# A change to a kernel

A Trainium2 kernel in raw Bass. Each change is traced through the code before it is run; then its result is given, and at the end why.

## The inputs

From the reference program:

~~~python
D_MODEL = 1024
BATCH = 1
SEQ = 256
DEPTH = 2
DEC_BATCH = 8
DEC_SEQ = 1
PAST_LEN = 2048
PAGE_SIZE = 128
GDN_HEADS = 4
GDN_DK = 128
GDN_DV = 128
GDN_CONV = 4
MLA_HEADS = 8
MLA_Q_LORA = 256
MLA_KV_LORA = 128
MLA_NOPE = 64
MLA_ROPE = 32
MLA_VDIM = 64
ROPE_BASE = 10000.0
ATTN_BLOCK = 128
ML_HEADS = 4
ML_DK = 64
ML_DV = 128
CHUNK = 64
D_FF = 2816
FFN_CONV = 3
NORM_EPS = 1e-6
GDN_QK = GDN_HEADS * GDN_DK
GDN_V = GDN_HEADS * GDN_DV
GDN_QKV = 2 * GDN_QK + GDN_V
MLA_QHEAD = MLA_NOPE + MLA_ROPE
MLA_V = MLA_HEADS * MLA_VDIM
MLA_SCALE = MLA_QHEAD ** -0.5
ML_QK = ML_HEADS * ML_DK
ML_V = ML_HEADS * ML_DV
ML_QKV = 2 * ML_QK + ML_V
IN_SIZES = (GDN_QKV, GDN_HEADS, GDN_HEADS, GDN_V, MLA_Q_LORA, MLA_KV_LORA, MLA_ROPE, ML_QKV, ML_HEADS, ML_HEADS, ML_V, 3 * D_MODEL)
IN_WIDTH = sum(IN_SIZES)
kernel_name = 'hybrid_gdn_mla_mlstm_convffn_step'
~~~

The reference program's inputs, by name, type and shape:

~~~text
x_prompt: float32 [1, 256, 1024]
x_sample: float32 [8, 1, 1024]
cache_kv_latent: float32 [2, 160, 128, 128]
cache_k_rope: float32 [2, 160, 128, 32]
state_gdn_conv: float32 [2, 8, 3, 1536]
state_gdn_S: float32 [2, 8, 4, 128, 128]
state_mlstm_C: float32 [2, 8, 4, 64, 128]
state_mlstm_n: float32 [2, 8, 4, 64]
state_mlstm_m: float32 [2, 8, 4]
state_ffn_conv: float32 [2, 8, 2, 2816]
page_table: int32 [8, 16]
norm1_g: float32 [2, 1024]
w_in: float32 [2, 1024, 7088]
gdn_conv_w: float32 [2, 4, 1536]
gdn_A_log: float32 [2, 4]
gdn_dt_bias: float32 [2, 4]
gdn_norm_g: float32 [2, 128]
mla_q_norm_g: float32 [2, 256]
mla_w_uq: float32 [2, 256, 768]
mla_kv_norm_g: float32 [2, 128]
mla_w_uk: float32 [2, 128, 512]
mla_w_uv: float32 [2, 128, 512]
ml_b_i: float32 [2, 4]
ml_b_f: float32 [2, 4]
ml_norm_g: float32 [2, 128]
w_branch_a: float32 [2, 512, 1024]
w_branch_b: float32 [2, 512, 1024]
w_branch_c: float32 [2, 512, 1024]
w_out: float32 [2, 1024, 1024]
norm2_g: float32 [2, 1024]
ffn_w_up: float32 [2, 1024, 5632]
ffn_conv_w: float32 [2, 3, 2816]
ffn_conv_b: float32 [2, 2816]
ffn_w_down: float32 [2, 2816, 1024]
final_norm_g: float32 [1024]
~~~

## The kernel

This version passes the check below. Parts that the changes do not touch are left out, as marked.

~~~python
from contextlib import ExitStack
import numpy as np
import concourse.bass as bass
from concourse import mybir
F32 = mybir.dt.float32
I32 = mybir.dt.int32
U32 = mybir.dt.uint32
ALU = mybir.AluOpType
ACT = mybir.ActivationFunctionType
AX_X = mybir.AxisListType.X
P = 128
D, KT = 1024, 8
L = 2
TP, NB = 256, 8
TT = TP + NB
# ... lines 16 to 18 left out
FFC = 22
# ... lines 20 to 23 left out
EPS = 1e-6
# ... lines 25 to 28 left out
SLOTS = 8
N_IN = 33
UNITS = N_IN + 24 + 12 + 8 + 2 * FFC + FFC
C_ID, C_ONE, C_INC, C_LVL = 0, 128, 256, 384
# ... lines 33 to 36 left out
SB = 19
Q_N1, Q_N2, Q_CW = 0, 8, 16
Q_GN, Q_QN, Q_KN, Q_MN = 64, 65, 67, 68
Q_FW, Q_FB, Q_NF = 69, 135, 157
Q_ROW = 165
N_PAR = 169
# ... lines 43 to 61 left out
LAST_PIECE = [k + 1 == len(PIECES) or PIECES[k + 1] != e for k, e in enumerate(PIECES)]
# ... lines 63 to 67 left out
def schedule():
    s, piece = [], [0]
    def add(name, n=1, reader="A", first=0):
        s.extend((name, i, reader) for i in range(first, first + n))
    def half(n):
        for _ in range(n):
            name, i, _, reader = PIECES[piece[0]]
            if LAST_PIECE[piece[0]]:
                s.append((name, i, reader))
            piece[0] += 1
# ... lines 78 to 84 left out
    for j in LAST_LEVELS:
# ... lines 86 to 91 left out
            add("kvT"); add("vvT", 1, "V")
# ... lines 93 to 99 stand in the diff
    s.extend(("bcN", i, "V") for i in (2, 3, 4, 5, 1, 0)); half(2)
    add("mkvT"); add("mvvT", 1, "V"); half(2)
# ... lines 102 to 130 left out
def turn_banks():
    first_page = {("ltr", 0): ("ss", 0), ("ltr", 16): ("ss", 1)}
    early = {e[0] for e in EARLY}
    bank_of, before, user, turn, held, mixed = {}, {}, {}, {8: -1, 6: -1, 2: -1}, set(), False
    for name, i, _ in SCHED:
        mixed = name == "l2" or mixed and name != "wb"
        for e in ([first_page[name, i]] if (name, i) in first_page else []) + [(name, i)]:
# ... lines 138 to 141 left out
            first, n = (0, 8) if not mixed else (6, 2) if name in early else (0, 6)
# ... lines 143 to 151 left out
SIGNALS = dict(
    branch_c=8, c_decayed=1, c_loaded=32, conv=12, conv_state=1, conv_tanh=12, decay_exp=1,
    decay_masked=1, diag_set=3, ffn_conv=22, ffn_sconv=2, ffn_stanh=2, ffn_tail=22, ffn_tanh=22, ffn_zeros=1, fh_loaded=16,
    hidden=2, hidden_norm=16, norm_raw=16, norm_square=16, norm_sum=14, hist_loaded=16, key_copied=2, key_turned=8, **{f"lat_in{n}": 32 for n in range(8)},
# ... lines 156 to 162 stand in the diff
    st_kr=16, st_m=16, st_pc=32, st_ps=16, st_sc=128, st_sn=32, st_sa=64, st_sb=64, scores_packed=2, solve_clear=1, v_diag=1, z_tanh=4,
# ... lines 164 to 166 left out
        self.arena, self.at, self.end = arena, at, end
# ... lines 168 to 175 left out
def build(nc, a):
    with ExitStack() as ctx:
        arena = ctx.enter_context(nc.sbuf_tensor("arena", [P, ARENA], F32))
        idx_raw = ctx.enter_context(nc.sbuf_tensor("idx_raw", [P, NB], I32))
        page_row = ctx.enter_context(nc.sbuf_tensor("page_row", [P, NB], U32))
        banks = ctx.enter_context(nc.psum_tensor("banks", [P, 8, 512], F32))
        fix = Region(arena, 0, ARENA)
        x = fix.take3(KT, TT)
        hn = fix.take3(KT, TT)
        ring = fix.take(SLOTS * 1024)
        const = fix.take(N_CONST)
        par = fix.take(N_PAR)
        same_wide = fix.take(152)
        prow = fix.take(4)
        pick, eighth = fix.take(40), fix.take(8)
# ... lines 191 to 210 left out
        ident = const[:, C_ID:C_ID + 128]
        ones = const[:, C_ONE:C_ONE + 128]
# ... lines 213 to 229 left out
        S = r.take3(NS, 128)
# ... lines 231 to 233 left out
        vd = scr[:, 0:1024].rearrange("p (n v) -> p n v", n=8)
        kvt = scr[:, 1024:1152]
# ... lines 236 to 244 left out
        raw, rms, nsum = l2sq, arena[:, a0 + 8 * TT:a0 + 9 * TT], arena[:, a0 + 9 * TT:a0 + 10 * TT]
        nsquare = arena[:, a0 + 10 * TT:a0 + 12 * TT].rearrange("p (k n) -> p k n", k=2)
# ... lines 247 to 253 left out
        cols = r.take(48)
# ... lines 255 to 260 left out
        kwpad, mvpad = r.take3(2, 32), r.take3(2, 32)
# ... lines 262 to 282 left out
        ckn, cqn = ckv, cq
# ... lines 284 to 290 stand in the diff
        ctxs = r.take3(8, 8)
# ... lines 292 to 312 left out
        krt, pp = r.take3(2, 512), r.take(512)
# ... lines 314 to 323 left out
        ends.append(r.at)
        assert max(ends) <= ARENA
        def sem(name):
            return ctx.enter_context(nc.semaphore(name))
        w_landed = [sem(f"w_landed{i}") for i in range(SLOTS)]
# ... lines 329 to 338 stand in the diff
        const_in, masks_in, idx_ready = sem("const_in"), sem("masks_in"), sem("idx_ready")
        x_in = [sem(f"x_in{i}") for i in range(4)]
        first_rows = sem("first_rows")
        blocks_set, picks_set, picks_zero = sem("blocks_set"), sem("picks_set"), sem("picks_zero")
# ... lines 343 to 348 stand in the diff
        given = {n: 0 for n in SIGNALS}
        NOUT = len(SCHED)
        def at(l, name, k):
            return signal[name], l * SIGNALS[name] + k
        def up(name, n=1):
            given[name] += n
            return signal[name], n
        def out(l, name, i=0):
            return out_ready, l * NOUT + WHERE[name, i] + 1
# ... lines 358 to 361 left out
        def read(name, i=0):
            reader, k = RANK[name, i]
            assert reads[reader] == k, (name, i, READS[reader][reads[reader]])
            reads[reader] += 1
# ... lines 366 to 371 stand in the diff
        def heads(ap, n):
# ... lines 373 to 386 left out
        def _(sp):
            units = a["weights"]
# ... lines 389 to 409 stand in the diff
                order, tile = [0], [0]
                def open_bank(name, i, *operands):
                    last = {}
                    for group in (BEFORE[name, i],) * (BEFORE[name, i] is not None) + operands:
# ... lines 414 to 428 left out
                def weights(dst, rhs, k, start=True, stop=True, needs=()):
                    for j in range(k):
                        if j < len(needs) and needs[j]:
# ... lines 432 to 438 stand in the diff
                                              start=(start and j == 0), stop=(stop and j == k - 1))
                        if part == 0:
                            assert j < k - 1
                            mm.then_inc(w_started, 1)
                        tile[0] += 1
                    return mm
                def key_weights(b, rhs, start, stop):
                    for j in range(4):
                        unit, part = divmod(l * UNITS * 8 + tile[0], 8)
                        slot = unit % SLOTS
                        if part == 0:
                            pe.wait_ge(w_landed[slot], landed[unit])
                        at_ = slot * 1024 + part * 128
# ... lines 452 to 454 left out
                        if part == 0:
                            mm.then_inc(w_started, 1)
# ... lines 457 to 462 left out
                def plain():
                    pe.sem_inc(spare["pe"], 1)
                piece, early = [0], [None]
                def half(n):
                    for _ in range(n):
                        k = piece[0]
                        name, i, parts, _ = PIECES[k]
                        first = k == 0 or LAST_PIECE[k - 1]
                        if (name, i) == ("wa", 0):
                            pe.wait_ge(*evac(l, "bcN", 5))
                        if (name, i) == ("wc", 0):
                            pe.wait_ge(*evac(l, "bcK", 3))
                        if first:
                            early[0] = open_bank(name, i)
                        rhs = oa if name == "wa" else oc if name == "wc" else hn if first else hn[:, 4:8, :]
                        if (name, i) == ("pa", 1):
                            mm = key_weights(early[0], rhs, first, LAST_PIECE[k])
                        else:
                            mm = weights(early[0][:, 0:TT], rhs, 4, first, LAST_PIECE[k])
                        if LAST_PIECE[k]:
                            in_order(name, i)
                            mm.then_inc(out_ready, 1)
                        piece[0] += 1
                def total(name, k):
# ... lines 487 to 520 left out
                def spread(name, h, row, first=0, last=TT):
# ... lines 522 to 677 left out
                for c_ in range(NCH):
                    b = claim("mqk", c_)
                    for h in range(NH):
                        mm = nc.tensor.matmul(b[:, h * P:(h + 1) * P], mk[:, h // 2, c_ * P:(c_ + 1) * P],
                                              mq[:, h, c_ * P:(c_ + 1) * P], start=True, stop=True)
# ... lines 683 to 689 stand in the diff
                    mm = nc.tensor.matmul(b[:, h * P:(h + 1) * P], vt[:, h, 0:P], pt[:, h, :], start=True, stop=True)
                mm.then_inc(out_ready, 1)
                b = claim("mc1", 0, ("mkT", 1))
# ... lines 693 to 698 left out
                def outer(j):
                    part, h = divmod(j, 4)
# ... lines 701 to 732 left out
                for i in (2, 3, 4, 5, 1, 0):
                    b = claim("bcN", i)
                    s, r_ = (32 * (i - 2), 0) if i >= 2 else (32 * (1 - i), 1)
                    nc.tensor.matmul(b[:, 0:TT], ident[s:s + 2, s + r_:s + r_ + 1].to_broadcast((2, P)), nrow[s:s + 2],
                                     start=True, stop=True).then_inc(out_ready, 1)
                half(2)
# ... lines 739 to 754 stand in the diff
                for n in range(NB):
                    for h in range(NH):
                        mm = nc.tensor.matmul(b[32 * h:32 * h + 32, 0:P], windows[:, h, 32 * n:32 * n + 32], C[:, 8 * (h // 2) + n, :],
                                              start=(n == 0), stop=(n == NB - 1), skip_group_check=True)
# ... lines 759 to 819 left out
                def values(g):
# ... lines 821 to 828 left out
                    for i in (2 * g, 2 * g + 1):
                        b = claim("pv", i, ("ptT", 3 * g + 2), ("uv", 1))
                        part = [slice(64 * j, 64 * j + 64) for j in range(2)]
# ... lines 832 to 836 left out
                        for j in range(2):
                            mm = nc.tensor.matmul(b[part[j], P:TP], v[j][1], ptt[:, 6 * i + 3 * j + 2, :], start=False, stop=True,
                                                  skip_group_check=True)
# ... lines 840 to 859 left out
                def pages(n):
                    g, s_ = divmod(n, 4)
                    pe.wait_ge(*at(l, f"lat_in{n}", 32))
                    if s_ == 0:
                        sb = open_bank("ss", g)
                    else:
                        sb = bank("ss", g)
                    for i in range(4):
                        b = claim("ltr", 4 * n + i)
                        for q in range(4):
                            r_ = 4 * i + q
                            mm = nc.tensor.transpose(b[:, q * P:(q + 1) * P], lat[n][:, r_ * P:(r_ + 1) * P], ident)
                        mm.then_inc(out_ready, 1)
                    half(1)
                    pe.wait_ge(*evac(l, "ltr", 4 * n + 2))
                    pe.wait_ge(*evac(l, "ltr", 4 * n + 3))
                    pe.wait_ge(*at(l, "key_turned", n + 1))
# ... lines 877 to 885 stand in the diff
                    else:
                        mm.then_inc(*up("page_scored"))
                def top(g):
                    pe.wait_ge(*at(l, "page_max", g + 1))
                    b = claim("mxT", g)
                    plain()
                    nc.tensor.transpose(b[0:1, 0:P], rmax[:, g:g + 1], ident).then_inc(out_ready, 1)
# ... lines 893 to 896 left out
                def turned(g):
                    if g:
                        half(1)
                    pe.wait_ge(*at(l, "page_sums", g + 1))
# ... lines 901 to 903 left out
                def context(g):
                    pe.wait_ge(*at(l, "powers_turned", g + 1))
# ... lines 906 to 944 left out
                for h in range(MH):
                    t, s_ = divmod(h, 2)
# ... lines 947 to 953 left out
                project("fg", 0, raw, needs=each("norm_raw", 8))
                total("n2", 14)
                project("fu", 0, raw)
                for j in range(1, FFC):
                    project("fg", j, hn, needs=each("hidden_norm", 8) if j == 1 else ())
                    project("fu", j, hn)
# ... lines 960 to 967 stand in the diff
            def preload():
                A(warm, ones[0:1, 0:1], ACT.Sqrt, scale=1.0 / D, bias=EPS)
            def load_par(l):
# ... lines 971 to 977 stand in the diff
                if k % 2 == 0:
                    act.wait_ge(x_in[k // 2], 16)
# ... lines 980 to 982 left out
            for l in range(L):
                reads["A"] = 0
                link, close = stepper(act, "act", l)
                def copy(dst, src, scale=1.0):
                    return A(dst, src, ACT.Copy, scale=scale)
                piece = [0]
                def half(n):
                    for _ in range(n):
                        name, i, _, reader = PIECES[piece[0]]
                        piece[0] += 1
                        if not LAST_PIECE[piece[0] - 1] or reader == "V":
                            continue
                        b = bank(name, i)
                        act.wait_ge(*out(l, name, i))
                        if name == "pm" and i < 2:
                            copy(mq[0:64, 2 * i, :], b[0:64, 0:TT])
                            last = copy(mq[64:128, 2 * i + 1, :], b[64:128, 0:TT])
                        elif name == "pm" and i < 4:
                            last = copy(mk[:, i - 2, :], b[:, 0:TT], 0.125)
                        elif name == "pm" and i < 8:
                            last = copy(mv[:, i - 4, :], b[:, 0:TT])
                        elif name == "pm":
                            last = A(mo[:, i - 8, :], b[:, 0:TT], ACT.Tanh, scale=0.5)
                        elif name == "pa" and i == 0:
                            last = copy(ckv, b[:, 0:TT])
                        elif name == "pa":
                            last = copy(cq[:, i - 2, :], b[:, 0:TT])
                        elif name == "ga":
                            last = A(mg[:, i, :], b[:, 0:TT], ACT.Tanh, scale=0.5)
                        else:
                            if name == "gb":
                                act.wait_ge(*at(l, "branch_c", i + 1))
                            last = A(gx[:, i, :], b[:, 0:TT], ACT.Tanh, scale=0.5)
                        last.then_inc(*read(name, i))
# ... lines 1017 to 1023 stand in the diff
                        copy(ci[:, j, 27:27 + TT], bank("pq", j)[:, 0:TT]).then_inc(*read("pq", j))
                    if j >= 2:
# ... lines 1026 to 1030 left out
                        A(thr[:, (j - 2) % 3, 0:TP], cvr[:, (j - 2) % 3, 0:TP], ACT.Tanh, scale=0.5).then_inc(*up("conv_tanh"))
                    if j == 2:
                        act.wait_ge(*out(l, "pG", BETA))
                        A(rows[:, R_B, :], bank("pG", BETA)[:, 0:TT], ACT.Tanh, scale=0.5).then_inc(*read("pG", BETA))
                    if j == 3:
                        act.wait_ge(*evac(l, "pG", FORGET))
                        link(A(rt[:, 2:4, :], rt[:, 0:2, :], ACT.Abs))
                        A(rt[:, 2:4, :], rt[:, 2:4, :], ACT.Exp, scale=-1.0).then_inc(*up("row_e"))
                        A(ea, prow[:, 0:1], ACT.Exp).then_inc(*up("row_ea"))
# ... lines 1040 to 1124 left out
                for c_ in range(NCH):
                    act.wait_ge(*out(l, "mkT", c_))
                    for h in range(NH):
                        k = (c_ * 6 + 5) * 4 + h
                        last = copy(kw[:, 4 * c_ + h, :], bank("mkT", c_)[:, h * 64:(h + 1) * 64], cols[:, k:k + 1])
                    last.then_inc(*read("mkT", c_))
                for c_ in range(NCH):
                    act.wait_ge(*out(l, "mvT", c_))
# ... lines 1133 to 1139 stand in the diff
                pair = bank("mc1")[:, 0:258].rearrange("p (t n) -> p t n", t=2)
                copy(c1, pair).then_inc(*read("mc1"))
                half(2)
                act.wait_ge(*evac(l, "os"))
# ... lines 1144 to 1150 left out
                A(nrow, bank("na")[:, 0:TT], ACT.Sqrt, scale=n_scale, bias=n_bias).then_inc(*read("na"))
                half(1)
                act.wait_ge(*out(l, "mn1"))
                copy(oc[:, :, P:TP], heads(bank("mn1"), P)).then_inc(*read("mn1"))
# ... lines 1155 to 1161 stand in the diff
                act.wait_ge(*out(l, "md"))
# ... lines 1163 to 1170 left out
                A(crow, crow, ACT.Sqrt, scale=1.0 / P, bias=1e-36).then_inc(*up("oc_root"))
# ... lines 1172 to 1174 left out
                for h in range(MH):
                    act.wait_ge(*out(l, "uq", h))
                    copy(qf[0:64, h, :], bank("uq", h)[0:64, 0:TT]).then_inc(*up("q_nope"))
# ... lines 1178 to 1263 left out
                for j in range(FFC):
# ... lines 1265 to 1274 left out
                    A(fth[:, j % 3, :], fcv[:, j % 3, :], ACT.Tanh, scale=0.5).then_inc(*up("ffn_tanh"))
                    if j in (SB, FFC - 1):
                        part = slice(0, SB) if j == SB else slice(SB, FFC)
                        act.wait_ge(*at(l, "ffn_sconv", 1 if j == SB else 2))
                        A(fts[:, part], fcs[:, part], ACT.Tanh, scale=0.5).then_inc(*up("ffn_stanh"))
# ... lines 1280 to 1282 left out
                    load_par(l + 1)
# ... lines 1284 to 1297 stand in the diff
                    dve.wait_ge(*square_of(k + 1))
                    if k > 1:
                        dve.wait_ge(*sum_of(k - 1))
                    tt_(nsum, nsum, nsquare[:, k % 2, :], ALU.add).then_inc(*sum_of(None))
            def norm_tile(m, k, first):
                norm_part(k, lambda c: up("norm_square") if c is None else at(m, "norm_square", first + c),
# ... lines 1304 to 1312 left out
            V.memset(n_bias, 4 * EPS).then_inc(picks_zero, 1)
# ... lines 1314 to 1318 left out
            for s, scale in ((0, 1.0 / P), (32, 1.0 / 256)):
                V.memset(n_scale[s:s + 2], scale)
                last = V.memset(n_bias[s:s + 2], EPS)
            last.then_inc(picks_zero, 1)
            dve.wait_ge(picks_zero, 2)
            for s in (0, 32):
# ... lines 1325 to 1331 stand in the diff
                    dve.wait_ge(*at(0, "norm_sum", k - 1))
                tt_(nsum, qkv[:, k, :], qkv[:, 0, :] if k == 1 else nsum, ALU.add).then_inc(*up("norm_sum"))
            for k in range(KT):
                if k % 2 == 0:
                    dve.wait_ge(x_in[k // 2], 16)
                ts(raw[:, k, :], x[:, k, :], par[:, Q_N1 + k:Q_N1 + k + 1], None, ALU.mult).then_inc(*up("norm_raw"))
# ... lines 1338 to 1352 left out
            for l in range(L):
                reads["V"] = 0
                link, close = stepper(dve, "dve", l)
                def normalise(name):
                    dve.wait_ge(*evac(l, name))
                    link(V.reciprocal(rms, rms))
                    for k in range(KT):
                        tt_(hn[:, k, :], raw[:, k, :], rms, ALU.mult).then_inc(*up("hidden_norm"))
# ... lines 1361 to 1365 left out
                V.tensor_copy(pack.rearrange("p k (q c) -> p k q c", q=4),
                              ring[:, 1024 * slot_:1024 * slot_ + 1024].rearrange("p (k q c) -> p k q c", k=KT, q=4)[:, :, :, 0:8]).then_inc(*up("packed"))
                normalise("n1")
                for j in range(2):
                    dve.wait_ge(*out(l, "pq", j))
                    tt_(ci[:, j, 27:27 + TT], bank("pq", j)[:, 0:TT], rms, ALU.mult).then_inc(*read("pq", j))
# ... lines 1372 to 1377 stand in the diff
                        if q == ALPHA:
                            ts(rt[:, 0, :], b, prow[:, 1:2], None, ALU.add).then_inc(*read("pG", q))
                        elif q == FORGET:
                            ts(rt[:, 1, :], b, prow[:, 3:4], -1.0, ALU.add, ALU.mult).then_inc(*read("pG", q))
                        else:
                            ts(rows[:, R_W, :], b, prow[:, 2:3], None, ALU.add).then_inc(*read("pG", q))
                def rows_u():
                    dve.wait_ge(*at(l, "row_e", 1))
                    e, u, d = rt[:, 2:4, :], rt[:, 4:6, :], rt[:, 6:8, :]
                    ts(u, e, 1.0, None, ALU.add).then_inc(*up("row_u"))
# ... lines 1388 to 1475 left out
                def unit(i):
# ... lines 1477 to 1516 left out
                def half(n):
                    for _ in range(n):
                        name, i, _, reader = PIECES[piece[0]]
                        piece[0] += 1
                        if LAST_PIECE[piece[0] - 1] and reader == "V":
                            if name == "pa":
                                early_pa(i)
                            elif name == "wa":
                                early_wa(i)
                            else:
                                early_wc(i)
# ... lines 1528 to 1636 left out
                tt_(mprod.rearrange("p (t s) n -> p t s n", s=2), mq_pairs[:, :, :, TP:TT],
                    mn.unsqueeze(2).to_broadcast((P, 2, 2, NB)), ALU.mult).then_inc(*up("msample_kv"))
                dve.wait_ge(*out(l, "sk"))
                stt(vnew, bank("sk")[:, 0:P], vrow_beta, vrow, ALU.mult, ALU.subtract).then_inc(*read("sk"))
                V.memset(vt[:, :, P:P + 1], 1.0).then_inc(*up("ones_column"))
                dve.wait_ge(*at(l, "mdecay_masked", 1))
                for c_ in range(NCH):
                    dve.wait_ge(*out(l, "mqk", c_))
                    tt_(pt[:, 4 * c_:4 * c_ + 4, :], dm[:, 4 * c_:4 * c_ + 4, :], heads(bank("mqk", c_), P), ALU.mult).then_inc(*read("mqk", c_))
                dve.wait_ge(*evac(l, "sk"))
                tt_(vd, vnew.unsqueeze(1).to_broadcast((P, NB, P)), eighth.unsqueeze(2).to_broadcast((P, NB, P)), ALU.mult).then_inc(*up("v_diag"))
                dve.wait_ge(*out(l, "os"))
# ... lines 1649 to 1655 stand in the diff
                    s = slot(j)
# ... lines 1657 to 1660 left out
                stt(oa, oa, par[:, Q_GN:Q_GN + 1], z, ALU.mult, ALU.mult).then_inc(*up("oa_scaled"))
                dve.wait_ge(*evac(l, "na"))
                V.reciprocal(nrow, nrow).then_inc(*up("na_root"))
# ... lines 1664 to 1678 left out
                stt(ckn, ckv, par[:, Q_KN:Q_KN + 1], bank("bcN", 1)[:, 0:TT], ALU.mult, ALU.mult).then_inc(*read("bcN", 1))
                dve.wait_ge(*out(l, "bcN", 0))
                for k in range(2):
                    last = stt(cqn[:, k, :], cq[:, k, :], par[:, Q_QN + k:Q_QN + k + 1], bank("bcN", 0)[:, 0:TT], ALU.mult, ALU.mult)
                last.then_inc(*read("bcN", 0))
# ... lines 1684 to 1690 stand in the diff
                half(2)
                dve.wait_ge(*at(l, "c_decayed", 1))
                for j in range(4):
                    dve.wait_ge(*out(l, "mout", j))
                    part, t = divmod(j, 2)
                    s = slice(8 * t + 4 * part, 8 * t + 4 * part + 4)
# ... lines 1697 to 1701 left out
                stt(oc, mo, 1.0, oc, ALU.add, ALU.mult).then_inc(*up("oc_raw"))
# ... lines 1703 to 1711 left out
                V.reciprocal(crow, crow).then_inc(*up("oc_inverse"))
                half(1)
                dve.wait_ge(*at(l, "st_ps", 16))
                V.memset(arena[:, ql_at:ql_at + 256], 0.0).then_inc(*up("query_zeros"))
                link(V.memset(arena[:, qr_at:qr_at + 1024], 0.0))
                for h in range(MH):
                    b = bank("uq", h)
                    dve.wait_ge(*out(l, "uq", h))
                    dve.wait_ge(*at(l, "q_nope", h + 1))
                    tt_(qf[64:128, h, :], b[64:128, 0:TT], rope[64:128, :], ALU.mult).then_inc(*read("uq", h))
                for i in range(4):
                    dve.wait_ge(*out(l, "bcK", i))
                    stt(oc[:, i, :], oc[:, i, :], par[:, Q_MN:Q_MN + 1], bank("bcK", i)[:, 0:TT], ALU.mult, ALU.mult).then_inc(*read("bcK", i))
# ... lines 1725 to 1727 left out
                link(tt_(q_sum, q_sin, qf[64:96, :, TP:TT], ALU.add))
# ... lines 1729 to 1736 stand in the diff
                    for h in range(4 * g, 4 * g + 4):
# ... lines 1738 to 1740 left out
                    s = slice(4 * g, 4 * g + 4)
                    V.tensor_reduce(mx[:, 0, s], ss[:, s, 0:P], AX_X, ALU.max)
                    link(V.tensor_reduce(mx[:, 1, s], ss[:, s, P:3 * P], AX_X, ALU.max))
                    ts(nmx[:, :, s], mx[:, :, s], -SCALE, None, ALU.mult).then_inc(*up("neg_max"))
                def divided(g):
                    dve.wait_ge(*at(l, "probs_raw", g + 1))
# ... lines 1747 to 1749 left out
                    tt_(ss[:, s, P:3 * P], ss[:, s, P:3 * P], smm[:, 1, s].unsqueeze(2).to_broadcast((P, 4, 2 * P)), ALU.mult).then_inc(*up("probs"))
# ... lines 1751 to 1754 left out
                for g in range(2):
                    s = slice(TP + 4 * g, TP + 4 * g + 4)
# ... lines 1757 to 1765 stand in the diff
                divided(0)
# ... lines 1767 to 1780 left out
                def pages(n):
# ... lines 1782 to 1784 left out
                    V.transpose(krt[:, n % 2, :], key[n]).then_inc(*up("key_turned"))
                    for i in (1, 3):
                        dve.wait_ge(*out(l, "ltr", 4 * n + i))
                        V.tensor_copy(ltt[:, n % 2, i, :], bank("ltr", 4 * n + i)).then_inc(*read("ltr", 4 * n + i))
# ... lines 1789 to 1806 left out
                def total(g):
# ... lines 1808 to 1872 left out
                for j in range(FFC):
# ... lines 1874 to 1890 left out
                    else:
                        link(tt_(hid[:, j, 0:TP], cv, bank("fu", j)[:, 0:TP], ALU.mult))
                        tt_(hid[:, j, 0:TP], hid[:, j, 0:TP], rms[:, 0:TP], ALU.mult)
                        tt_(us[:, j, :], bank("fu", j)[:, TP:TT], rms[:, TP:TT], ALU.mult).then_inc(*read("fu", j))
# ... lines 1895 to 1905 left out
                ts(page_row[:], page_row[:], float(NPOOL * 8), None, ALU.add).then_inc(*up("next_rows"))
                for n in range(8):
                    dve.wait_ge(*out(l, "fd", n))
# ... lines 1909 to 1925 stand in the diff
            tt_ = nc.gpsimd.tensor_tensor
            dma(const[:, 0:C_INC], a["const"][:, 0:C_INC]).then_inc(const_in, 16)
            dma(idx_raw[:], a["pages"]).then_inc(idx_ready, 16)
            def plain():
                pool.sem_inc(spare["pool"], 1)
# ... lines 1931 to 1933 left out
            def states(l):
# ... lines 1935 to 1937 left out
                for s, part in enumerate(halves):
                    dma(mn[part], row("n0", l).rearrange("p (t s n) -> p s t n", t=2, s=2)[:, s]).then_inc(*up("n_loaded", 16))
# ... lines 1940 to 1942 left out
            pool.wait_ge(x_in[3], 16)
# ... lines 1944 to 1951 left out
            for l in range(L):
# ... lines 1953 to 2030 left out
                for j in range(4):
# ... lines 2032 to 2034 left out
                    for s, part in enumerate(halves):
                        dma(row("sc_o", l).rearrange("p (t s n) -> p s t n", t=2, s=2)[:, s, t, 512 * k:512 * k + 512],
                            C[part, 8 * t + 4 * k:8 * t + 4 * k + 4, :].rearrange("p n v -> p (n v)")).then_inc(*up("st_sc", 16))
                pool.wait_ge(*evac(l, "md"))
                pool.wait_ge(*at(l, "st_ps", 16))
                for s in (64, 96):
                    nc.gpsimd.tensor_copy(kf[s:s + 32, :, 0:TP], kr[64:96, 0:TP].unsqueeze(1).to_broadcast((32, MH, TP))).then_inc(*up("key_copied"))
                    pool.wait_ge(*at(l, "key_copied", 1 + (s == 96)))
                def gather(n):
                    rows_ = bass.IndirectOffsetOnAxis(page_row[:, n:n + 1], 0)
                    nc.gpsimd.indirect_dma_start(lat[n], None, a["lat"], rows_).then_inc(*up(f"lat_in{n}", 16))
                    nc.gpsimd.indirect_dma_start(key[n], None, a["key"], rows_).then_inc(*up(f"lat_in{n}", 16))
# ... lines 2047 to 2050 left out
                for n in range(2):
                    gather(n)
                pool.wait_ge(*evac(l, "bcK", 3))
                pool.wait_ge(*at(l, "st_sc", 128))
                plain()
                for n in range(2, 4):
# ... lines 2057 to 2063 stand in the diff
                plain()
                dma(fs[:, :, 0:16], a["ffn0"][l].rearrange("p (j n) -> p j n", j=FFC)).then_inc(*up("fh_loaded", 16))
                for j in range(FFC):
                    pool.wait_ge(*evac(l, "fg", j))
                    plain()
# ... lines 2069 to 2079 left out
                if l + 1 < L:
                    plain()
                    states(l + 1)
                    pool.wait_ge(*out(l, "fd", 7))
                    pool.wait_ge(*at(l, "next_rows", 1))
# ... lines 2085 to 2090 stand in the diff
    return w.reshape(k // P, P, n // P, P).transpose(2, 1, 0, 3)
# ... lines 2092 to 2100 left out
    before = [small, qkv, zz]
# ... lines 2102 to 2108 left out
    up = tiles(w_up)
# ... lines 2110 to 2134 left out
def kernel(**inputs):
# ... lines 2136 to 2146 left out
    par = np.zeros((L, P, N_PAR), f32)
# ... lines 2148 to 2210 left out
~~~

## The check

Each version is built for the chip and then run in the instruction-level simulator with its race detector on. The run must end, and the outputs must be finite and agree with the reference within bounds. A version can fail by a data race, a semaphore race, a deadlock, NaN or inf, wrong values, a read of memory that it has not written, or a refusal by the build. The simulator fills memory that was never written with NaN and refuses most reads of bytes that still belong to an earlier tile.

## Change 1, to the kernel above

~~~diff
--- before.py
+++ after.py
@@ -93,7 +93,7 @@
         half(1)
     add("vn0"); half(1); add("s1"); add("o0"); add("ks", 1, "V"); half(1); add("vn1"); half(1); add("o1"); add("s2", 1, "V")
     add("bcM", 4, "V"); half(1); add("bcI", 4, "V"); half(1)
-    add("mkT", 2); add("mvT", 2); add("sk", 1, "V"); add("mqk", 2, "V"); add("os", 1, "V"); half(1)
+    add("mkT", 2); add("mvT", 2); add("sk", 1, "V"); add("mqk", 2, "V"); add("os", 1, "V"); half(2)
     add("mn0"); add("mc1"); half(2)
     add("out", 4, "V"); half(1); add("na"); add("out", 4, "V", 4); half(1)
     add("mn1"); add("mc2", 1, "V"); half(3)
@@ -156,7 +156,7 @@
     inverse=1, inverse_turned=1, m_loaded=64, mdecay_exp=1, mdecay_in=4, mdecay_masked=1, merged=8, mla_q=16, mla_kv=16,
     msample_kv=1, mv_diag=1, n_loaded=32, neg_max=2, new_products=1, next_rows=1,
     oa_scaled=1, oa_squares=1, oc_raw=1, oc_root=1, oc_inverse=1, oc_squares=1, ones_column=1, pads_zero=2,
-    page_max=2, powers_turned=2, page_scored=6, ctx_added=2, page_sums=2, par_loaded=80, packed=1, probs=2, probs_raw=2, qk_squares=1, q_nope=8, query_zeros=1,
+    page_max=2, powers_turned=2, page_scored=6, ctx_added=2, page_sums=2, par_loaded=16, prow_loaded=64, packed=1, probs=2, probs_raw=2, qk_squares=1, q_nope=8, query_zeros=1,
     l2_root=1, na_root=1, query_blocks=1, row_e=1, row_ea=1,
     row_ln=1, row_m=1, row_m0=1, row_u=1, rows_act=1, rows_dve=1, s_decayed=8, s_loaded=16,
     sample_pads=1, window_zero=1, sconv=1, sconv_tanh=1, silu=13, st_ckv=16, st_conv=16, st_ffn=16,
@@ -284,7 +284,7 @@
         r = Region(arena, g0, s_at)
         qr_at = r.at
         r.take(1056)
-        qr_pad = arena[:, qr_at:qr_at + 1024].rearrange("p (i g s m) -> p i g s m", i=4, g=2, s=4)
+        qr_pad = arena[:, qr_at:qr_at + 1024].rearrange("p (g s m) -> p g s m", g=2, s=4)
         ckb = r.take3(2, P)[0:32]
         snew, pnew, pnr = r.take(2)[0:32], r.take(2)[0:32], r.take(2)[0:32]
         rmax, negm, psum, rsum = r.take(2), r.take(2), r.take(2), r.take(2)
@@ -329,10 +329,10 @@
         runs, landed, total = [], [], [0] * SLOTS
         for u in range(L * UNITS):
             i, j = STREAM[2 * (u % UNITS)], STREAM[2 * (u % UNITS) + 1]
-            runs.append([(i, 0, 2)] if i % 2 == 0 and j == i + 1 else [(i, 0, 1), (j, 1, 1)])
-            total[u % SLOTS] += 16 * len(runs[-1])
+            runs.append([(i, 0, 2)] if u and i % 2 == 0 and j == i + 1 else [(i, 0, 1), (j, 1, 1)])
+            total[u % SLOTS] += 16 * len(runs[-1]) if u else 16
             landed.append(total[u % SLOTS])
-        w_started = sem("w_started")
+        w_started, first_half = sem("w_started"), sem("first_half")
         out_ready = sem("out_ready")
         read_by = {"A": sem("read_by_scalar"), "V": sem("read_by_vector")}
         own = {e: sem(f"own_{e}") for e in ("act", "dve", "pool")}
@@ -343,6 +343,8 @@
         layer_open = sem("layer_open")
         spare = {e: sem(f"spare_{e}") for e in ("pe", "pool")}
         last_square, last_root, last_norm, y_out = sem("last_square"), sem("last_root"), sem("last_norm"), sem("y_out")
+        last_inverse, last_spread, last_copy, last_scaled, last_pool = (
+            sem(f"last_{n}") for n in ("inverse", "spread", "copy", "scaled", "pool"))
         rows_clear = sem("rows_clear")
         last_sum, last_total = sem("last_sum"), sem("last_total")
         signal = {n: sem(n) for n in SIGNALS}
@@ -366,6 +368,7 @@
             return read_by[reader], 1
         def bank(name, i=0):
             return banks[:, BANK_OF[name, i], :]
+        roots, totals, last_rms = cols[:, 0:3], bank("fd", 0)[:, 0:3], bank("fd", 1)[:, 0:TT]
         def slot(j):
             k = 8 * (j % 4) + 4 * (j // 4)
             return slice(k, k + 4)
@@ -389,21 +392,24 @@
             def load_x(i):
                 sp.dma_start(x[:, 2 * i:2 * i + 2, :].rearrange("p k n -> p (k n)"), a["x"][:, 2 * TT * i:2 * TT * (i + 1)]).then_inc(x_in[i], 16)
             sp.dma_start(par, a["par"][0]).then_inc(*up("par_loaded", 16))
-            load_x(0)
             for u in range(L * UNITS):
                 slot = (u % SLOTS) * 1024
                 if u == 1:
-                    for i in range(1, 4):
+                    for i in range(2, 4):
                         load_x(i)
                 if u >= SLOTS:
                     sp.wait_ge(w_started, u - SLOTS + 2)
                 for h, at_, n in runs[u]:
+                    if u == 0 and at_ == 0:
+                        sp.dma_start(ring[:, 0:512], units[h // 2][:, 512 * (h % 2):512 * (h % 2) + 512]).then_inc(first_half, 16)
+                        load_x(1)
+                        continue
                     sp.dma_start(ring[:, slot + 512 * at_:slot + 512 * (at_ + n)],
                                  units[u // UNITS * UNITS + h // 2][:, 512 * (h % 2):512 * (h % 2 + n)]).then_inc(w_landed[u % SLOTS], 16)
-            for i in range(4):
-                sp.wait_ge(last_norm, 2 * i + 3)
-                sp.dma_start(a["y"][:, 2 * TT * i:2 * TT * (i + 1)], hn[:, 2 * i:2 * i + 2, :].rearrange("p k n -> p (k n)")).then_inc(y_out, 16)
-            sp.wait_ge(y_out, 64)
+            for k, n in ((0, 2), (2, 2), (4, 1)):
+                sp.wait_ge(last_norm, k + n)
+                sp.dma_start(a["y"][:, TT * k:TT * (k + n)], hn[:, k:k + n, :].rearrange("p k n -> p (k n)")).then_inc(y_out, 16)
+            sp.wait_ge(y_out, 80)
         @block.tensor
         def _(pe):
             for l in range(L):
@@ -432,7 +438,9 @@
                             pe.wait_ge(*needs[j])
                         unit, part = divmod(l * UNITS * 8 + tile[0], 8)
                         slot = unit % SLOTS
-                        if part == 0:
+                        if unit == 0 and part == 0:
+                            pe.wait_ge(first_half, 16)
+                        elif part == 0 or unit == 0 and part == 4:
                             pe.wait_ge(w_landed[slot], landed[unit])
                         at_ = slot * 1024 + part * 128
                         mm = nc.tensor.matmul(dst, ring[:, at_:at_ + 128], rhs[:, j, :],
@@ -683,7 +691,7 @@
                     mm.then_inc(out_ready, 1)
                 b = claim("os", 0, ("sk", 0))
                 nc.tensor.matmul(heads(b[:, 0:NS], NB), vnew, vsel, start=True, stop=True).then_inc(out_ready, 1)
-                half(1)
+                half(2)
                 pe.wait_ge(*at(l, "ones_column", 1))
                 b = claim("mn0", 0, ("mqk", 0), ("mvT", 1))
                 for h in range(NH):
@@ -739,16 +747,20 @@
                 pe.wait_ge(*at(l, "msample_kv", 1))
                 b = claim("mkvT")
                 plain()
-                nc.tensor.transpose(b[0:64, 0:P], kwpad.rearrange("p t n -> p (t n)"), ident).then_inc(out_ready, 1)
+                nc.tensor.transpose(b[0:64, 0:P], kwpad.rearrange("p t n -> p (t n)"), ident)
+                nc.tensor.matmul(b[64:128, 0:P], kwpad.rearrange("p t n -> p (t n)"), ident, start=True, stop=True,
+                                 skip_group_check=True).then_inc(out_ready, 1)
                 b = claim("mvvT")
                 plain()
-                nc.tensor.transpose(b[0:64, 0:P], mvpad.rearrange("p t n -> p (t n)"), ident).then_inc(out_ready, 1)
+                nc.tensor.transpose(b[0:64, 0:P], mvpad.rearrange("p t n -> p (t n)"), ident)
+                nc.tensor.matmul(b[64:128, 0:P], mvpad.rearrange("p t n -> p (t n)"), ident, start=True, stop=True,
+                                 skip_group_check=True).then_inc(out_ready, 1)
                 half(2)
                 pe.wait_ge(*at(l, "mv_diag", 1))
                 for j in range(4):
                     part, t = divmod(j, 2)
                     b = claim("mout", j, ("mkvT", 0))
-                    nc.tensor.matmul(b, kvt[32 * t:32 * t + 32, :], vd[32 * t:32 * t + 32, 4 * part:4 * part + 4, :].rearrange("p n v -> p (n v)"),
+                    nc.tensor.matmul(b, kvt[32 * j:32 * j + 32, :], vd[32 * j:32 * j + 32, 4 * part:4 * part + 4, :].rearrange("p n v -> p (n v)"),
                                      start=True, stop=True).then_inc(out_ready, 1)
                 half(1)
                 b = claim("mq", 0, ("mout", 3))
@@ -877,9 +889,7 @@
                     for i in range(4):
                         nc.tensor.matmul(heads(sb[32 * i:32 * i + 32, :], 32), ql_pad[:, g, s_, :], turned_lat(n)[:, :, 32 * i:32 * i + 32],
                                          start=(s_ == 0), stop=False, skip_group_check=True)
-                    for i in range(4):
-                        mm = nc.tensor.matmul(sb[32 * i:32 * i + 32, :], qr_pad[:, i, g, s_, :], krt[:, n % 2, :],
-                                              start=False, stop=(s_ == 3), skip_group_check=True)
+                    mm = nc.tensor.matmul(sb, qr_pad[:, g, s_, :], krt[:, n % 2, :], start=False, stop=(s_ == 3), skip_group_check=True)
                     if s_ == 3:
                         in_order("ss", g)
                         mm.then_inc(out_ready, 1)
@@ -960,8 +970,19 @@
                 for n in range(8):
                     project("fd", n, hid, FFC, needs=[] if n else [at(l, "hidden", 1)] + [None] * (SB - 1) + [at(l, "hidden", 2)])
                 assert order[0] == NOUT and tile[0] == UNITS * 8 and piece[0] == len(PIECES)
-            pe.wait_ge(last_sum, 7)
-            nc.tensor.matmul(banks[:, 0, 0:TT], ones, nsum, start=True, stop=True).then_inc(last_total, 1)
+            tokens = [slice(0, P), slice(P, TP), slice(TT - P, TT)]
+            pe.wait_ge(last_sum, 6)
+            for i, s in enumerate(tokens):
+                nc.tensor.matmul(totals[:, i:i + 1], nsum[:, s], ones[:, 0:1], start=True, stop=False, skip_group_check=True)
+            pe.wait_ge(last_square, KT)
+            for i, s in enumerate(tokens):
+                mm = nc.tensor.matmul(totals[:, i:i + 1], nsquare[:, 1, s], ones[:, 0:1], start=False, stop=True, skip_group_check=True)
+            mm.then_inc(last_total, 1)
+            pe.wait_ge(last_inverse, 1)
+            for i, s in enumerate(tokens[:2]):
+                nc.tensor.matmul(last_rms[:, s], roots[:, i:i + 1].to_broadcast((P, P)), ident, start=True, stop=True, skip_group_check=True)
+            nc.tensor.matmul(last_rms[:, TP:TT], roots[96:128, 2:3].to_broadcast((32, P)), ident[96:128, P - NB:P],
+                             start=True, stop=True, skip_group_check=True).then_inc(last_spread, 1)
         @block.scalar
         def _(act):
             A = nc.scalar.activation
@@ -971,7 +992,8 @@
                 if l:
                     nc.scalar.dma_start(par, a["par"][l]).then_inc(*up("par_loaded", 16))
                 for s in range(0, P, 32):
-                    nc.scalar.dma_start(prow[s:s + 4, :], a["par"][l][0:4, Q_ROW:Q_ROW + 4]).then_inc(*up("par_loaded", 16))
+                    nc.scalar.dma_start(prow[s:s + 4, :], a["par"][l][0:4, Q_ROW:Q_ROW + 4]).then_inc(*up("prow_loaded", 16))
+            nc.scalar.dma_start(x[:, 0:2, :].rearrange("p k n -> p (k n)"), a["x"][:, 0:2 * TT]).then_inc(x_in[0], 16)
             act.wait_ge(rows_clear, 1)
             load_par(0)
             for k in range(KT):
@@ -1017,7 +1039,7 @@
                 act.wait_ge(layer_open, l + 1)
                 act.wait_ge(*out(l, "n1"))
                 A(rms, bank("n1")[:, 0:TT], ACT.Sqrt, scale=1.0 / D, bias=EPS).then_inc(*read("n1"))
-                act.wait_ge(*at(l, "par_loaded", 80))
+                act.wait_ge(*at(l, "prow_loaded", 64))
                 for j in range(14):
                     if 2 <= j < 12:
                         act.wait_ge(*out(l, "pq", j))
@@ -1133,7 +1155,7 @@
                     copy(vt[:, 4 * c_:4 * c_ + 4, 0:P], heads(bank("mvT", c_), P)).then_inc(*read("mvT", c_))
                 act.wait_ge(*at(l, "mdecay_in", 4))
                 A(dm, dm, ACT.Exp, scale=-1.0).then_inc(*up("mdecay_exp"))
-                half(1)
+                half(2)
                 act.wait_ge(*out(l, "mn0"))
                 copy(oc[:, :, 0:P], heads(bank("mn0"), P)).then_inc(*read("mn0"))
                 act.wait_ge(*out(l, "mc1"))
@@ -1155,7 +1177,7 @@
                 half(5)
                 act.wait_ge(*out(l, "mkvT"))
                 act.wait_ge(*out(l, "out", 7))
-                copy(kvt[0:64, :], bank("mkvT")[0:64, 0:P]).then_inc(*read("mkvT"))
+                copy(kvt, bank("mkvT")[:, 0:P]).then_inc(*read("mkvT"))
                 half(3)
                 act.wait_ge(*out(l, "mq"))
                 copy(mrows, bank("mq")[:, 0:P]).then_inc(*read("mq"))
@@ -1284,14 +1306,23 @@
                 assert reads["A"] == len(READS["A"])
                 close()
             act.wait_ge(last_total, 1)
-            A(rms, banks[:, 0, 0:TT], ACT.Sqrt, scale=1.0 / D, bias=EPS).then_inc(last_root, 1)
+            A(roots, totals, ACT.Sqrt, scale=1.0 / D, bias=EPS).then_inc(last_root, 1)
+            act.wait_ge(last_spread, 1)
+            A(rms, last_rms, ACT.Copy).then_inc(last_copy, 1)
+            for k, n in ((5, 1), (6, 2)):
+                act.wait_ge(last_pool, k + n - 5)
+                nc.scalar.dma_start(a["y"][:, TT * k:TT * (k + n)], hn[:, k:k + n, :].rearrange("p k n -> p (k n)")).then_inc(y_out, 16)
         @block.vector
         def _(dve):
             V = nc.vector
             stt, tt_, ts = V.scalar_tensor_tensor, V.tensor_tensor, V.tensor_scalar
             def norm_part(k, square_of, sum_of, first=0):
                 V.tensor_tensor(nsquare[:, k % 2, :] if k else nsum, x[:, k, :], x[:, k, :], ALU.mult).then_inc(*square_of(None))
-                if first is not None:
+                if first is None:
+                    ts(raw[:, k, :], x[:, k, :], par[:, Q_NF + k:Q_NF + k + 1], None, ALU.mult).then_inc(last_scaled, 1)
+                    if k == KT - 1:
+                        return
+                else:
                     ts(raw[:, k, :], x[:, k, :], par[:, (Q_N2 if first else Q_N1) + k:(Q_N2 if first else Q_N1) + k + 1], None,
                        ALU.mult).then_inc(*up("norm_raw"))
                 if k:
@@ -1325,7 +1356,7 @@
                 V.memset(n_scale[s:s + 1], 4.0 / P)
                 last = V.memset(n_bias[s:s + 1], 4 * EPS)
             last.then_inc(picks_set, 1)
-            dve.wait_ge(*at(0, "par_loaded", 80))
+            dve.wait_ge(*at(0, "par_loaded", 16))
             def add_square(k):
                 dve.wait_ge(*at(0, "norm_square", k + 1))
                 if k > 1:
@@ -1372,6 +1403,7 @@
                 dve.wait_ge(*out(l, "pS"))
                 tt_(strips, bank("pS")[:, 0:TT], rms, ALU.mult).then_inc(*read("pS"))
                 def gates():
+                    dve.wait_ge(*at(l, "prow_loaded", 64))
                     for q in (ALPHA, FORGET, INPUT):
                         dve.wait_ge(*out(l, "pG", q))
                         b = bank("pG", q)[:, 0:TT]
@@ -1649,7 +1681,7 @@
                 V.tensor_copy(oa[:, :, TP:TT], heads(bank("os")[:, 0:NS], NB)).then_inc(*read("os"))
                 V.memset(windows[:, :, 8:240:33], 0.0)
                 V.tensor_copy(windows[:, :, 0:232:33], mq[:, :, TP:TT])
-                half(6)
+                half(7)
                 dve.wait_ge(*at(l, "s_decayed", 8))
                 def add_outer(j):
                     dve.wait_ge(*out(l, "out", j))
@@ -1684,7 +1716,7 @@
                 half(2)
                 dve.wait_ge(*out(l, "mvvT"))
                 dve.wait_ge(*out(l, "out", 7))
-                tt_(vd[0:64], bank("mvvT")[0:64, 0:P].unsqueeze(1).to_broadcast((64, NB, P)), eighth[0:64].unsqueeze(2).to_broadcast((64, NB, P)),
+                tt_(vd, bank("mvvT")[:, 0:P].unsqueeze(1).to_broadcast((P, NB, P)), eighth.unsqueeze(2).to_broadcast((P, NB, P)),
                     ALU.mult).then_inc(*up("mv_diag"))
                 dve.wait_ge(*at(l, "mv_diag", 1))
                 dve.sem_inc(*read("mvvT"))
@@ -1729,8 +1761,8 @@
                 V.tensor_copy(ckrep.rearrange("p (n h) -> p n h", h=8), ckn[:, TP:TT].unsqueeze(2).to_broadcast((P, 8, 8)))
                 for i in range(4):
                     for g in range(2):
-                        at_ = i * 256 + P * g
-                        last = V.tensor_copy(arena[32 * i:32 * i + 32, qr_at + at_:qr_at + at_ + 160].rearrange("p (s m) -> p s m", s=4)[:, :, 0:8],
+                        at_ = qr_at + 512 * g + 32 * i
+                        last = V.tensor_copy(arena[32 * i:32 * i + 32, at_:at_ + 544].rearrange("p (s m) -> p s m", s=4)[:, :, 0:8],
                                              q_sum[:, :, 4 * g:4 * g + 4].rearrange("p h s -> p s h"))
                 last.then_inc(*up("query_blocks"))
                 def masked(g):
@@ -1757,9 +1789,9 @@
                     tt_(lat_new[:, 32 * g:32 * g + 32].rearrange("p (s m) -> p s m", s=4),
                         arena[:, ql_at + P * g:ql_at + P * g + 160].rearrange("p (s m) -> p s m", s=4)[:, :, 0:8],
                         ckn[:, s].unsqueeze(2).to_broadcast((P, 4, 8)), ALU.mult)
-                    at_ = qr_at + 512 + P * g
+                    at_ = qr_at + 512 * g + 64
                     last = tt_(key_new[:, 32 * g:32 * g + 32].rearrange("p (s m) -> p s m", s=4),
-                               arena[64:96, at_:at_ + 160].rearrange("p (s m) -> p s m", s=4)[:, :, 0:8],
+                               arena[64:96, at_:at_ + 544].rearrange("p (s m) -> p s m", s=4)[:, :, 0:8],
                                kr[64:96, s].unsqueeze(2).to_broadcast((32, 4, 8)), ALU.mult)
                 last.then_inc(*up("new_products"))
                 half(2)
@@ -1909,17 +1941,17 @@
                     stt(x[:, n, :], bank("fd", n)[:, 0:TT], 0.5, x[:, n, :], ALU.mult, ALU.add).then_inc(*read("fd", n))
                     dve.wait_ge(*evac(l, "fd", n))
                     if l + 1 < L:
-                        dve.wait_ge(*at(l + 1, "par_loaded", 80))
+                        dve.wait_ge(*at(l + 1, "par_loaded", 16))
                         norm_tile(l + 1, n, 0)
                     else:
                         last_tile(n)
                 assert reads["V"] == len(READS["V"])
                 close()
             dve.wait_ge(last_root, 1)
-            V.reciprocal(rms, rms).then_inc(last_norm, 1)
-            dve.wait_ge(last_norm, 1)
-            for k in range(KT):
-                stt(hn[:, k, :], x[:, k, :], par[:, Q_NF + k:Q_NF + k + 1], rms, ALU.mult, ALU.mult).then_inc(last_norm, 1)
+            V.reciprocal(roots, roots).then_inc(last_inverse, 1)
+            dve.wait_ge(last_spread, 1)
+            for k in range(5):
+                tt_(hn[:, k, :], raw[:, k, :], last_rms, ALU.mult).then_inc(last_norm, 1)
         @block.gpsimd
         def _(pool):
             dma = nc.gpsimd.dma_start
@@ -2057,7 +2089,10 @@
                     gather(n)
                 pool.wait_ge(*evac(l, "pv", 3))
                 plain()
-                for n in range(4, NB):
+                gather(4)
+                for n in range(5, NB):
+                    pool.wait_ge(*out(l, "ltr", 4 * (n - 4) + 3))
+                    plain()
                     gather(n)
                 pool.wait_ge(*evac(l, "ov"))
                 pool.wait_ge(*at(l, "st_ckv", 16))
@@ -2085,6 +2120,10 @@
                     plain()
                     history(l + 1)
                 close()
+            pool.wait_ge(last_copy, 1)
+            pool.wait_ge(last_scaled, KT)
+            for k in range(5, KT):
+                tt_(hn[:, k, :], raw[:, k, :], rms, ALU.mult).then_inc(last_pool, 1)
         assert not [n for n in SIGNALS if given[n] != L * SIGNALS[n]], given
 def tiles(w):
     k, n = w.shape
~~~

### Trace

1. The hunks in order.
- `schedule`: `half(1)` becomes `half(2)` after `os`. PE and ACT follow, and DVE has `half(6)` to `half(7)`.
- `SIGNALS`: `par_loaded` 80 to 16, new `prow_loaded=64`.
- `qr_pad`: layout (i g s m) becomes (g s m), with m = 128. Its writes, its product reads and the `krt` matmul follow.
- `runs`, `landed`: unit 0 is split, with new semaphore `first_half`.
- New tail semaphores, and `roots`, `totals`, `last_rms` in `cols`, bank `fd 0` and bank `fd 1`.
- SP: x loads are moved, `y` goes out as tiles 0-4, the last wait is 80.
- PE: unit 0 waits, `mkvT`/`mvvT` doubled to 128 rows, `mout` row tiles, new final sum and spread.
- ACT: x load 0, `kvt` copy over 128 rows, final root, copy and two `y` DMAs.
- DVE: `norm_part` for the last norm, `prow` wait, `vd` over 128 rows, final scaling of tiles 0-4.
- Pool: gathers 5-7 each wait on `ltr`; final scaling of tiles 5-7.

2. The halves. Schedule, PE and ACT each gain one and DVE's combined run gains one, so the reading order stays aligned across engines. Is there a surplus piece at the end? `piece[0] == len(PIECES)` is asserted and no printed line gives one back, but `PIECES` and several `half` sites are left out. That cannot be decided from the printed lines.

3. `par_loaded`. Layer 0 has one increment of 16 from SP, layer 1 one from ACT, so `at(l, ..., 16)` is 16 and 32. `prow` has four loads of 16 per layer, so the waits are 64 and 128, every increment so far. ACT waits before `A(ea, prow[:, 0:1], ...)`, and DVE waits at the top of `gates`. ACT's dropped wait for `par` is covered: `n1` depends on DVE sums issued after DVE's own wait for `par`. This closes.

4. Unit 0. `runs[0]` is always `[(i,0,1),(j,1,1)]`. The first DMA gives `first_half` 16 and the second gives `w_landed[0]` 16, and `landed[0]` is 16. PE part 0 waits the first and part 4 the second, before reading `ring[:, 512:...]`. Could another reader of the ring meet unit 0? DVE reads in the order `pq 0`, `pq 1`, `pS`, with the small unit behind `pS`, so the packed unit is not unit 0 and the first tile belongs to `pq 0`. Unit 8 waits `w_started` 2, which follows both waits. x loads: 0 on ACT, 1 inside u = 0, 2 and 3 at u = 1; each is issued once. This closes.

5. `qr_pad`. For g = 1, i = 3 the start is 512 + 96 = 608, and the step between s is 544 / 4 = 136. The last element touched is 608 + 408 + 7 = 1023, inside the 1024 zeroed, although the slice text ends at 1152. In block s the columns are 32i + 8s onward, which matches m. `key_new` takes 512g + 64, the i = 2 block, at partitions 64-95. The one matmul gives each 32-row strip what four gave, with `start=False` onto columns that the four strip matmuls had already marked. This closes.

6. `mkvT`. The transpose writes rows 0-63 and the matmul rows 64-127; the identity product gives the same transpose. Does its start flag clear the first half? The Trainium skill's PSUM page limits the clearing to the quadrants written, and these differ. `mout` j = 2 uses rows 64-95, the copy of t = 0, and j = 3 the copy of t = 1, matching `divmod(j, 2)`. `kvt` and `vd` are now written over all 128 partitions before `mout`. Whether `eighth` holds its pattern on rows 64-127 rests on a left-out line, though `v_diag` already uses it over all P.

7. Gathers. Gather 5 waits `out("ltr", 7)`, gather 6 `ltr` 11, gather 7 `ltr` 15. Page 1 needs only `lat_in1`, gathered earlier; page 3 needs `lat_in3`. No cycle appears.

8. The last norm on DVE. Squares increment `last_square` for k = 0..7, reaching 8. Sums increment for k = 1..6, reaching 6, since k = 7 returns early. PE waits `last_sum` 6, when `nsum` holds tiles 0-6, then `last_square` 8, when `nsquare[:, 1]` holds tile 7. The slot 7 % 2 = 1 was last read by the sum of k = 5, which k = 6 waited for. Counts agree.

9. The final PE sums. All three columns lie in bank `fd 0`. Each lhsT is 128 columns wide, so each output covers all 128 partitions, four quadrants. By hand:
- i = 0, `start=True`: column 0 = sum of tiles 0-6, bit set on column 0.
- i = 1, `start=True`: column 1 written; what becomes of column 0's bit?
- i = 2, `start=True`: column 2 written.
The PSUM page of the Trainium skill says a first-matmul flag clears the written-bits of the whole 2 KiB bank in the written quadrants, leaving the data. After i = 1 column 0's bit is clear, and after i = 2 column 1's bit is clear too. Only column 2 has its bit.
The second pass uses `start=False`. Columns 0 and 1 find the bit clear and overwrite, so they keep only tile 7's squares. Column 2 adds and is right. `skip_group_check=True` silences the group check and changes no bit.

10. The size of that. `roots` = sqrt(total / 1024 + EPS) for tokens 0-127 and 128-255 then uses 128 of 1024 features. With tiles of like size the root is about 1/sqrt(8) of the true one, and after `V.reciprocal` the outputs for those 256 tokens are about 2.8 times too large. Finite, and far off. Tokens 256-263 come from column 2 at partitions 120-127, matched by `ident[96:128, P - NB:P]`, and are right.

11. The spread and the writes. `last_rms` is a different fd bank, written after every fd read through `last_inverse`. Its three matmuls cover disjoint columns with no later accumulation, so the cleared bits do no harm there. DVE reads `raw` tiles 0-4, whose scalings precede the eighth square in the chain it waited on; Pool waits `last_scaled` 8 and `last_copy`. Pool reads `rms` in SBUF and not PSUM, which is legal. `y_out`: three SP and two ACT DMAs make 80. This closes.

12. One further concern: after `last_spread`, ACT copies `last_rms` while DVE multiplies from the same bank, and nothing orders them. The PSUM page counts two reads by different engines as a bank collision. They touch memory with reads only, so whether the race detector reports it depends on how it treats read against read.

13. Weighing. The loss of tiles 0-6 in `totals` columns 0 and 1 happens on every schedule, and the simulator follows the written-bits. The unordered pair of reads in bank `fd 1` ranks second because it needs a collision check on reads. The count of halves stays undecided. The forecast is finite but wrong `y` for the 256 prefill tokens.

Verdict before the run: it gives wrong values (chance of passing: 5 in 100).

### Result

The version failed with a data race.

~~~text
PsumBankConflict: PSUM bank conflict (core 0): Activation READ(banks) and the earlier DVE READ(banks) both use PSUM bank 1, partitions 0-31, and nothing orders them: the earlier instruction is DVE instruction #1376 and engine Activation is only synchronized with DVE instructions through #1371.
Prior Instruction I-9824 : DVE TensorTensor out=[dt.float32@arena_set+3168:[[53180, 128], [1, 264]]] in=[dt.float32@arena_set+40526:[[53180, 128], [1, 264]], dt.float32@banks_set+512:[[4096, 128], [1, 264]]] op=AluOpType.mult  update:S[last_norm]++1
Current Instruction I-7026 : ACT Activation wait:S[last_spread]>=1 out=[dt.float32@arena_set+41582:[[53180, 128], [1, 264]]] in=[dt.float32@banks_set+512:[[4096, 128], [1, 264]], 0, 1, 0] func=ActivationFunctionType.Copy  update:S[last_copy]++1
~~~

## Trying a fix

Step 12 found it: Activation's `last_rms` copy and DVE's fifth multiply (#1376) read bank 1, and DVE is ordered only through #1371. DVE must wait for `last_copy`, keeping its PSUM operand. Step 9's cleared bits, hidden by this stop, need each `totals` column finished before the next start flag.

~~~diff
--- before.py
+++ after.py
@@ -975,6 +975,6 @@
             for i, s in enumerate(tokens):
                 nc.tensor.matmul(totals[:, i:i + 1], nsum[:, s], ones[:, 0:1], start=True, stop=False, skip_group_check=True)
-            pe.wait_ge(last_square, KT)
-            for i, s in enumerate(tokens):
+                if i == 0:
+                    pe.wait_ge(last_square, KT)
                 mm = nc.tensor.matmul(totals[:, i:i + 1], nsquare[:, 1, s], ones[:, 0:1], start=False, stop=True, skip_group_check=True)
             mm.then_inc(last_total, 1)
@@ -1950,5 +1950,5 @@
             dve.wait_ge(last_root, 1)
             V.reciprocal(roots, roots).then_inc(last_inverse, 1)
-            dve.wait_ge(last_spread, 1)
+            dve.wait_ge(last_copy, 1)
             for k in range(5):
                 tt_(hn[:, k, :], raw[:, k, :], last_rms, ALU.mult).then_inc(last_norm, 1)
~~~

`last_copy` rises after the Activation read, which itself waited for `last_spread`, so the DVE reads follow both the matmuls and the copy. Each `totals` column now gets its start and its addition back to back; later start flags clear only bits of finished columns. No new wait closes a cycle, and no count changes. The remaining risk is the unseen Pool multiplies, the output DMAs and the first comparison of values. Chance of passing: 84 in 100.

The patched version passed the check.

The run confirms that with both hunks the check passes, though the patched version was not run on a chip. It cures the bank conflict by real order and gives up the overlap of the copy with DVE's multiplies. "DVE must wait for `last_copy`" is too strong: giving the two readers separate banks, or making ACT's copy wait for DVE's five multiplies, would also order or part them. DVE reading `rms` instead would still need the wait, since ACT's copy writes `rms`. The `totals` hunk was not tested alone; it moves the sums of columns 1 and 2 behind `last_square`.

## Why change 1 failed

The rule that decides is the check's: two engines that use one PSUM bank in the same 32-partition quadrant must be ordered, reads included. A shared wait on the producer gives no such order. Before the change ACT alone read the final sum from PSUM, and DVE's scaling read `rms` in SBUF, after `last_root`.

The second rule is the zero region, from the PSUM page of the Trainium skill: a start flag clears the written-bits of its bank in the written quadrants and leaves the data. A column must therefore get its last addition before another start flag in that bank and those quadrants, or only the first column may carry the flag.

A chip would be harmed if the reads overlap: that page reports `PSUM_COLLISION` and wrong data for a ScalarE read with a VectorE read. Not run on a chip.

The trace in hindsight. Step 12 held the right pair but left open whether a detector reports reads against reads, and step 13 ranked it second. The PSUM page, which step 12 cites, counts them as a collision, and nothing printed orders the two readers, so the pair deserved the first place.

The ranking also compared the wrong things. Wrong values are found by comparing outputs at the end, while an unordered pair stops the run when it is met. Step 11 closed with "This closes" after covering the writes to `last_rms` and Pool's reads, without asking whether its two direct readers were ordered.

The second fault, steps 9 and 10, stands by the zero-region rule, but its wrong values were never reached, and no run tested it alone. The patched version does not have it: each column is started and finished before the next start flag.

To carry over. When a change makes a second engine read a PSUM result directly, check that the two readers are ordered or use different banks or different quadrants; a common wait on the producer orders neither against the other, and read against read counts.
